# A change to a kernel

A Trainium2 kernel in raw Bass. Each change is traced through the code before it is run; then its result is given, and at the end why.

## The inputs

From the reference program:

~~~python
D_MODEL = 1024
BATCH = 1
SEQ = 512
DEPTH = 2
N_EVEN = (DEPTH + 1) // 2
N_ODD = DEPTH // 2
POOL_WINDOWS = (2, 4, 8, 16)
POOL_GROUPS = 4
POOL_WIDTH = D_MODEL // 2
POOL_GDIM = POOL_WIDTH // POOL_GROUPS
SGU_GROUPS = 4
SGU_WIDTH = D_MODEL // 2
SGU_GDIM = SGU_WIDTH // SGU_GROUPS
SGU_CHUNK = 128
EVEN_IN = POOL_WIDTH + 2 * SGU_WIDTH
EVEN_MIX = POOL_WIDTH + SGU_WIDTH
NSA_HEADS = 8
NSA_KV_GROUPS = 2
NSA_HPG = NSA_HEADS // NSA_KV_GROUPS
NSA_HEAD_DIM = 64
NSA_WIDTH = NSA_HEADS * NSA_HEAD_DIM
NSA_KV_WIDTH = NSA_KV_GROUPS * NSA_HEAD_DIM
CMP_BLOCK = 32
CMP_STRIDE = 16
CMP_HIDDEN = 128
SEL_BLOCK = 64
SEL_TOPK = 16
WINDOW = 512
Q_BLOCK = 128
FORCE_SCORE = 1.0e4
ROPE_THETA = 500000.0
ROPE_DIM = NSA_HEAD_DIM // 4
RET_HEADS = 4
RET_HEAD_DIM = 128
RET_WIDTH = RET_HEADS * RET_HEAD_DIM
RET_CHUNK = 128
RET_THETA = 10000.0
ODD_IN = NSA_WIDTH + 6 * NSA_KV_WIDTH + 3 * NSA_HEADS + 4 * RET_WIDTH
ODD_MIX = NSA_WIDTH + RET_WIDTH
NEG_INF = -1.0e30
SEG = 128
def setup_inputs(seed=0):
    out = dict(first_inputs(seed))
    for name, value in second_inputs(seed + 1).items():
        if name != "x":
            out[name + "_2"] = value
    return out
def setup_inputs(seed=0):
    import zlib
    import numpy as np
    out = dict(_drawn_inputs(seed))
    spreads = {}
    factors = {'ev_sgu_ln_b': 4.5,
     'od_cmp_k_pos': 8.0,
     'attn_norm_2': 3.878,
     'out_norm_dil_2': 5.611,
     'out_norm_fox_2': 5.974,
     'ffn_norm_2': 7.216,
     'b_router_group_2': 8.0,
     'b_router_expert_2': 8.0,
     'final_norm_2': 2.728}
    for name, (base, spread) in spreads.items():
        noise = np.random.default_rng([zlib.crc32(name.encode()), seed]).standard_normal(out[name].shape)
        drawn = base * np.exp(spread * noise) if base else spread * noise
        out[name] = __import__('jax').numpy.asarray(drawn.astype(out[name].dtype))
    for name, factor in factors.items():
        out[name] = (out[name] * factor).astype(out[name].dtype)
    return out
~~~

## The kernel

This version passes the check below. Parts that the changes do not touch are left out, as marked.

~~~python
import numpy as np
from contextlib import ExitStack
import concourse.bass as bass
from concourse import mybir
fp32 = mybir.dt.float32
fp32r = mybir.dt.float32r
bf16 = mybir.dt.bfloat16
i32 = mybir.dt.int32
ALU = mybir.AluOpType
ACT = mybir.ActivationFunctionType
AX = mybir.AxisListType
P = 128
D = 1024
T = 512
MT = T // P
KT = D // P
# ... lines 17 to 19 left out
OD = 3352
W2 = 3080
DH = 64
NH = 8
RH, RD = 4, 128
# ... lines 25 to 33 stand in the diff
RQ_, RK_, RV_, RG_ = 1304, 1816, 2328, 2840
QA_, KA_, VA_, QF_, KF_, VF_, FP_ = 0, 512, 1024, 1536, 2048, 2560, 3072
TW = 640
class Chain:
    def __init__(self, eng, sem, base=0):
        self.eng, self.sem, self.n = eng, sem, base
    def add(self, ins):
        ins.then_inc(self.sem, 1)
        self.n = self.n + 1
    def wait(self):
# ... lines 44 to 50 stand in the diff
        def sb(name, shape, dt=fp32):
            return ctx.enter_context(nc.sbuf_tensor(name, shape, dt))
        def sem(name):
            return ctx.enter_context(nc.semaphore(name))
        OPS_AT = -(-nc.sbuf_base // 32) * 32
        RING_AT = OPS_AT + 4 * 2 * KT * T
        sb("arena", [P, 2 * KT * T + 3 * WR])
        OPS = nc.alloc_sbuf_tensor_at("OPS", [P, 2 * KT, T], fp32, offset=OPS_AT)
        OPS_R = nc.alloc_sbuf_tensor_at("OPS_R", [P, 2 * KT, T], fp32r, offset=OPS_AT)
        RING = nc.alloc_sbuf_tensor_at("RING", [P, 3 * WR], fp32, offset=RING_AT)
        RING_R = nc.alloc_sbuf_tensor_at("RING_R", [P, 3 * WR], fp32r, offset=RING_AT)
        HT = OPS[:, 0:KT]
        HTH, HTL = OPS_R[:, 0:KT], OPS_R[:, KT:2 * KT]
        BIAS = OPS[:, KT:KT + NH]
        X = sb("X", [P, MT, D])
        Y = sb("Y", [P, MT, D])
        Z = sb("Z", [P, MT * OD])
        ST = sb("ST", [P, 2112])
        WK = sb("WK", [P, 3072])
        PR = WK[:, 0:1024].rearrange("p (s n) -> p s n", s=2)
        SBI = WK[:, 1024:2048].rearrange("p (s n) -> p s n", s=2)
        PTS = WK[:, 2048:3072].rearrange("p (s k n) -> p s k n", s=2, k=4)
        SIL = WK[:, 0:1536].rearrange("p (s n) -> p s n", s=3)
        RAW = WK[:, 2048:3072].rearrange("p (s n) -> p s n", s=2)
        GP = sb("GP", [P, 2, D])
        ident = sb("ident", [P, P])
# ... lines 77 to 79 left out
        causal_b = sb("causal_b", [P, P], bf16)
        cmask_b = sb("cmask_b", [P, MT, NC + 1], bf16)
        gains = sb("gains", [P, 7, KT])
# ... lines 83 to 89 stand in the diff
        ring_full = [sem(f"ring_full{i}") for i in range(3)]
        s_whi = sem("weights_high")
# ... lines 92 to 95 left out
        def ring_slot(n):
            return RING[:, (n % 3) * WR:(n % 3 + 1) * WR]
# ... lines 98 to 105 left out
        def split_chunk(eng, name, n, it=0):
            c, o = chunks[n], (n % 3) * WR
            raw, high = slice(o, o + c["words"]), slice(o + HW, o + HW + c["words"])
            if name == "act":
                eng.wait_ge(ring_full[n % 3], it * 32 + c["value"])
                nc.scalar.activation(RING_R[:, high], RING[:, raw], ACT.Copy).then_inc(s_whi, 1)
            else:
                eng.wait_ge(s_whi, it * 3 + c["splits"])
                nc.vector.tensor_tensor(RING_R[:, raw], RING[:, raw], RING_R[:, high].bitcast(fp32), ALU.subtract).then_inc(s_wlo, 1)
# ... lines 115 to 119 left out
        def wait_split(eng, n, it=0):
# ... lines 121 to 128 left out
        def load_chunk(eng, n):
# ... lines 130 to 132 left out
            for dst, src in chunks[n]["loads"]:
                eng.dma_start(dst, src).then_inc(ring_full[n % 3], 16)
# ... lines 135 to 143 left out
        class Norm:
# ... lines 145 to 157 left out
            def act(self, act):
                np_ = len(self.parts)
                def stats(m):
                    act.wait_ge(self.ready[0], self.ready[1](m))
                    for i, (c0, c1) in enumerate(self.parts):
# ... lines 163 to 166 left out
                        nc.scalar.activation(stat[:, 16 + 8 * i + m:17 + 8 * i + m], stat[:, 8 * i + m:8 * i + m + 1],
                                             ACT.Sqrt, bias=stat[:, 60:61], scale=1.0 / (c1 - c0)).then_inc(self.stats.sem, 1)
# ... lines 169 to 185 left out
            def place(self, t, u):
                m, hf = u // 2, u % 2
                return t[:, 4 * hf:4 * hf + 4, m * P:(m + 1) * P]
            def dve(self, dve):
                np_ = len(self.parts)
                for m in range(MT):
                    if self.normed:
                        self.reciprocals(dve, m)
                        for i, (c0, c1) in enumerate(self.parts):
# ... lines 195 to 201 stand in the diff
                self.evac(dve, MT - 1)
            def reciprocals(self, dve, m):
# ... lines 204 to 211 left out
            def evac(self, dve, m):
                for hf in range(2):
                    u = 2 * m + hf
                    dve.wait_ge(*self.tr.at(u + 1))
                    dst = RAW[:, hf, :].rearrange("p (a b) -> p a b", a=4) if self.split else self.place(HT, u)
# ... lines 217 to 220 left out
                    if self.gain is None:
                        nc.vector.tensor_copy(dst, src).then_inc(done, 1)
                    else:
                        g = gains[:, self.gain, 4 * hf:4 * hf + 4].unsqueeze(2).to_broadcast([P, 4, P])
                        nc.vector.tensor_tensor(dst, src, g, ALU.mult).then_inc(done, 1)
                for u in range(2 * m, 2 * m + 2 if self.split else 0):
                    dve.wait_ge(*self.hi.at(u + 1))
                    nc.vector.tensor_tensor(self.place(HTL, u), RAW[:, u % 2, :].rearrange("p (a b) -> p a b", a=4),
                                            self.place(HTH, u).bitcast(fp32), ALU.subtract).then_inc(self.ht.sem, 1)
# ... lines 230 to 245 left out
        class Proj:
            def __init__(self, name, norm, w, width, dst, fn):
# ... lines 248 to 252 left out
                for j, (c0, c1) in enumerate(self.cols):
                    wd = c1 - c0
# ... lines 255 to 268 left out
            def pe(self, pe):
                for j, (c0, c1) in enumerate(self.cols):
                    wd = c1 - c0
# ... lines 272 to 288 left out
            def wait_cols(self, eng, n):
                for e in ("act", "dve"):
                    eng.wait_ge(*self.out[e].at(sum(w[0] == e for w in self.who[:MT * n])))
# ... lines 292 to 312 left out
        class Down:
# ... lines 314 to 354 left out
            def split_hidden(self, eng, name, j):
# ... lines 356 to 361 left out
                else:
                    eng.wait_ge(*self.xhi.at(j + 1))
                    nc.vector.tensor_tensor(HTL[:, o:o + 2, :], z, HTH[:, o:o + 2, :].bitcast(fp32), ALU.subtract).then_inc(self.xlo.sem, 1)
# ... lines 365 to 371 left out
            def act(self, act):
# ... lines 373 to 375 left out
                for m in range(MT):
# ... lines 377 to 380 left out
                    nc.scalar.activation(stat[:, 16 + m:17 + m], stat[:, m:m + 1], ACT.Sqrt,
                                         bias=stat[:, 60:61], scale=1.0 / D).then_inc(self.st.sem, 1)
# ... lines 383 to 665 left out
        def angles_dve(dve):
# ... lines 667 to 679 left out
            c1 = 6.28125
# ... lines 681 to 851 left out
        class Attention:
# ... lines 853 to 869 left out
            def pe(self, pe):
                us, NU = self.units, self.NU
                def scores(it, u):
# ... lines 873 to 878 left out
                    if x["mask"] is not None:
                        mask, c0 = x["mask"]
                        nc_ = nc.tensor.matmul(PB[:, u % 2, c0:w], ident_b[:], mask, start=False, stop=True)
                    nc_.then_inc(self.qk, 1)
                def turned(it, u):
                    x = us[u]
                    pe.wait_ge(self.ex, it * NU + u + 1)
                    w = x["w"]
                    for b in range((w + P - 1) // P):
                        bw = min(P, w - b * P)
                        t = nc.tensor.transpose(PB[0:bw, 2 + u % 2, b * P:(b + 1) * P],
                                                PR[:, u % 2, b * P:b * P + bw], ident[:])
                    t.then_inc(self.tr, 1)
# ... lines 892 to 905 left out
                with pe.Fori(0, self.pairs) as it:
                    ns = len(self.staged)
                    pe.wait_ge(self.stg, it * self.n_pool + self.n_qk)
                    for k, (src, dst, scale) in enumerate(self.staged):
                        if k >= 2:
                            pe.wait_ge(self.te, it * ns + k - 1)
                        rows = src.shape[2]
# ... lines 913 to 947 left out
            def out_T(self, eng, it, u):
# ... lines 949 to 951 left out
                rows = min(w, P)
                n = (w + P - 1) // P
                src = PB[0:rows, 2 + u % 2, 0:n * P]
                dst = PTS[0:rows, u % 2, 0:n, :].rearrange("p a b -> p (a b)")
# ... lines 956 to 959 left out
            def dve(self, dve):
# ... lines 961 to 974 left out
                def add_out(it, u, cnt):
# ... lines 976 to 978 left out
                    def step(ins):
                        cnt[0] += 1
                        ins.then_inc(self.sc, 1)
                        dve.wait_ge(self.sc, it * ns_ + cnt[0])
# ... lines 983 to 1030 left out
        def nsa_pool(pool):
            pool.wait_ge(t_o, RH + 1)
            with pool.Fori(0, 4) as it:
                pool.wait_ge(nsa.tm, it * 2)
                for g in range(2):
                    nc.gpsimd.tensor_copy(stv(g, DH), Zo[:, :, bass.ds(it * DH + g * 4 * DH, DH)]).then_inc(nsa.stg, 1)
# ... lines 1037 to 1044 left out
        def nsa_keys_act(act):
            for k, dst in enumerate(ksT + kwT):
                act.wait_ge(k_mm, k + 1)
                nc.scalar.activation(dst, PB[0:DH, k, :], ACT.Copy).then_inc(k_ev, 1)
        n_y1 = Norm("y1", Y, (nsa.oe, lambda m: 2 + nsa.pairs * nsa.NU), [(0, D)], normed=False)
        d_od = Down("od_out", KT, a["od_w_out"][0], 2, lambda eng, k: eng.wait_ge(*n_y1.ready_tile(MT - 1)))
# ... lines 1051 to 1070 left out
        def forget_dve(dve):
# ... lines 1072 to 1075 left out
            ch.wait()
            ch.add(nc.vector.tensor_scalar(lt[:, 0], lf[:], -1.0, None, ALU.mult))
            ch.wait()
# ... lines 1079 to 1081 left out
            ch.wait()
# ... lines 1083 to 1110 left out
        def bias_dve(dve):
            dve.wait_ge(b_mm, 1)
            for k, (c0, c1) in enumerate(((0, 512), (512, TW))):
                nc.vector.tensor_tensor(brow[:, c0:c1], PB[0:NH, 6 + k, 0:c1 - c0], badd[:, c0:c1], ALU.add).then_inc(b_sb, 1)
# ... lines 1115 to 1119 left out
        def bias_turn_dve(dve):
            dve.wait_ge(*p_2.mm.at((MT + 1) * len(p_2.cols)))
            dve.wait_ge(b_ld, 32)
            for half in range(2):
                nc.vector.tensor_copy(BIAS[:, 4 * half:4 * half + 4, :], bias_raw[half][:, :, T - 1::-1]).then_inc(b_rev, 1)
        STG = sb("STG", [P, 12 * 264 - 2112])
# ... lines 1126 to 1147 left out
        def two_pool(pool):
# ... lines 1149 to 1156 left out
            with pool.Fori(0, 4) as it:
                def z(base, p):
                    return Z2[:, :, bass.ds(it * 2 * DH + (p * DH + base), DH)]
                for p in range(2):
                    h = lambda k: c8[:, k, :, bass.ds(it * 2 + p, 1)]
                    for k, src in enumerate((QA_, KA_, QF_, KF_)):
                        dst = st2(6 * p + k, DH + 2 if k in (2, 3) else DH)
                        nc.gpsimd.tensor_copy(dst[:, :, 0:DH], z(src, p)).then_inc(two.stg, 1)
# ... lines 1165 to 1172 left out
        n_y2 = Norm("y2", Y, (two.oe, lambda m: 2 + two.pairs * two.NU), [(0, 512), (512, D)], gain=5)
        d_2 = Down("out2", KT, a["w_out_2"][0], None, lambda eng, k: eng.wait_ge(*n_y2.ready_tile(MT - 1)))
        n6 = Norm("n6", X, d_2.ready(), [(0, D)], rows=GP[:, 0, :], split=False)
        o_ = [0]
        Zr = lambda words: (Z[:, o_[0]:o_[0] + words], o_.__setitem__(0, o_[0] + words))[0]
        wrt = Zr(KT * 36).rearrange("p (k n) -> p k n", k=KT)
# ... lines 1179 to 1185 stand in the diff
        sel, se_t = L(EG), L(EG)
        oh1, oh2 = L(EG), L(EG)
        v1, v2, w1_, w2_, pm = L(1), L(1), L(1), L(1), L(1)
        a1, a2, aa = L(NE), L(NE), L(NE)
        rank, t32 = L(NE), L(NE)
        cnt_ = Zr(NE)
        nblk = Zr(NE)
        bend, bst, t32b = Zr(NE), Zr(NE), Zr(NE)
# ... lines 1194 to 1207 stand in the diff
        q_ex = sem("router_exp")
        q_rk = sem("router_rank_mm")
        q_oh = sem("router_onehot")
        q_id = sem("router_index_mm")
        q_done = sem("router_done")
        s_h2 = sem("h2_rows_stored")
# ... lines 1214 to 1220 stand in the diff
                    t = nc.tensor.matmul(PB[:, 4, m * 36:(m + 1) * 36], HT[:, k, m * P:(m + 1) * P], wrt[:, k, :],
                                         start=(k == 0), stop=(k == KT - 1))
            t.then_inc(q_mm, 1)
            pe.wait_ge(q_done, 1)
            for m in range(MT):
                for j in range(m + 1):
                    t = nc.tensor.matmul(PB[:, 5, m * NE:(m + 1) * NE], strict if j == m else ones[:], aa[:, j, :],
                                         start=(j == 0), stop=(j == m))
            t.then_inc(q_rk, 1)
            for j in range(MT):
                t = nc.tensor.matmul(PB[:, 6, 0:NE], ones[:], aa[:, j, :], start=(j == 0), stop=(j == MT - 1))
# ... lines 1232 to 1238 stand in the diff
            nc.scalar.activation(g_t, g_t, ACT.Exp).then_inc(q_ex, 1)
            act.wait_ge(q_ch, ROUTER_V)
# ... lines 1241 to 1247 stand in the diff
                ch.wait() if ch.n else None
                ch.add(nc.vector.tensor_tensor(o, x, y, op))
            def ts(o, x, s1, s2, op0, op1=None):
                ch.wait()
                ch.add(nc.vector.tensor_scalar(o, x, s1, s2, op0, op1) if op1 is not None
                       else nc.vector.tensor_scalar(o, x, s1, None, op0))
            def red(o, x, op):
                ch.wait()
                ch.add(nc.vector.tensor_reduce(o, x, AX.X, op))
# ... lines 1257 to 1266 left out
            ch.wait()
# ... lines 1268 to 1287 left out
            ch.wait()
            nc.vector.tensor_tensor(aa, a1, a2, ALU.add).then_inc(q_done, 1)
            dve.wait_ge(q_ex, 2)
            ts(w1_, w2_, 1.0, None, ALU.add)
            ch.wait()
            ch.add(nc.vector.reciprocal(w1_, w1_))
            tt(w2_, w2_, w1_, ALU.mult)
            tt(w1_, w1_, g1, ALU.mult)
            tt(w2_, w2_, g1, ALU.mult)
            dve.wait_ge(q_rk, 2)
            ch.wait()
# ... lines 1299 to 1331 stand in the diff
                tt(pm, pm, sl, ALU.add)
                for m in range(MT):
                    if n >= 2:
# ... lines 1335 to 1366 stand in the diff
        m_si = sem("expert_silu")
        m_h = sem("expert_hidden")
        m_ht = sem("hidden_T_mm")
# ... lines 1370 to 1514 stand in the diff
        l_st = sem("last_std")
# ... lines 1516 to 1527 stand in the diff
                for k, r in enumerate((R1, R2)):
                    nc.gpsimd.indirect_dma_start(
                        r[:, m % 2, :], None, slot_dram[:, :],
                        bass.IndirectOffsetOnAxis(ap=si[:, k, m:m + 1], axis=0)).then_inc(l_g[m % 2], 16)
# ... lines 1532 to 1546 left out
        def last_act(act):
            for m in range(MT):
# ... lines 1549 to 1552 left out
                nc.scalar.activation(stat[:, 16 + m:17 + m], stat[:, m:m + 1], ACT.Sqrt, bias=stat[:, 60:61],
                                     scale=1.0 / D).then_inc(l_st, 1)
# ... lines 1555 to 1558 left out
        def _(sp):
            sp.dma_start(ident[:], a["c_ident"]).then_inc(s_const, 16)
            sp.dma_start(X[:], a["x"][0].rearrange("(m p) n -> p m n", p=P)).then_inc(s_x, 16)
            for n in range(3):
                load_chunk(sp, n)
            for n in range(3, len(chunks)):
                load_chunk(sp, n)
            moe_sync(sp)
            for m in range(MT):
                sp.wait_ge(l_y, m + 1)
                sp.dma_start(out_v[:, m, :], Y[:, m, :]).then_inc(s_out, 16)
            sp.wait_ge(s_out, 16 * MT)
# ... lines 1571 to 1577 stand in the diff
                                   a["attn_norm_2"][0])):
                pool.dma_start(gains[:, i, :], v.rearrange("(k p) -> p k", p=P), allow_slow_non_contiguous=True
# ... lines 1580 to 1585 left out
            for dst, src in ((poolA, a["c_poolA"]), (poolB, a["c_poolB"]),
# ... lines 1587 to 1592 left out
                pool.dma_start(dst, src, allow_slow_non_contiguous=True).then_inc(s_ev, 16)
            load_gain(pool, 0)
            load_gain(pool, 1)
            for dst, src in ((posi[:], a["positions"][0].rearrange("(m p) -> p m", p=P)),
# ... lines 1597 to 1601 left out
                pool.dma_start(dst, src, allow_slow_non_contiguous=True).then_inc(s_od, 16)
            for dst, src in ((bfr[:], a["b_forget_2"].to_broadcast([P, NH])), (rb[:], a["rel_bias_2"])):
                pool.dma_start(dst, src, allow_slow_non_contiguous=True).then_inc(s_2, 16)
# ... lines 1605 to 1608 left out
            pool.dma_start(gnr, a["od_ret_gn_g"].to_broadcast([P, 512])).then_inc(s_ret, 16)
# ... lines 1610 to 1614 left out
            for dst, src in ((ohot, a["c_onehot"]), (badd, a["c_badd"].to_broadcast([NH, TW]))):
                pool.dma_start(dst, src, allow_slow_non_contiguous=True).then_inc(s_2b, 16)
# ... lines 1617 to 1623 left out
            load_gain(pool, 5)
            pool.wait_ge(*n5.ready_tile(MT - 1))
# ... lines 1626 to 1639 stand in the diff
            moe_pool(pool)
            last_pool(pool)
# ... lines 1642 to 1747 left out
def shape_constants():
# ... lines 1749 to 1766 left out
    tq = np.arange(MT)[None, :] * P + p
# ... lines 1768 to 1770 left out
    cm[:, :, :NC] = np.where(np.arange(NC) * CS + CB - 1 <= tq[:, :, None], 0, -BIG)
    k["c_cmask"] = cm
    dist = np.arange(TW) - (P - 1)
    d = np.maximum(dist, 1).astype(f)
    large = 16 + (np.log(d / f(16)) / f(np.log(2048 / 16)) * f(16)).astype(np.int32)
    bucket = np.where(dist < 16, np.maximum(dist, 0), np.minimum(large, 31))
    ok = dist >= 0
# ... lines 1778 to 1790 stand in the diff
    from concourse.bass_utils import run_bass_kernel_spmd
    nc = bacc.Bacc("TRN2", target_bir_lowering=False, num_devices=1)
    arrays = {n: np.ascontiguousarray(v) for n, v in inputs.items()}
    arrays.update(shape_constants())
    aps = {n: nc.dram_tensor("in_" + n, v.shape, mybir.dt.from_np(v.dtype), kind="ExternalInput").ap()
           for n, v in arrays.items()}
    out = nc.dram_tensor("out_x", (1, T, D), fp32, kind="ExternalOutput").ap()
# ... lines 1798 to 1800 left out
~~~

## The check

Each version is built for the chip and then run in the instruction-level simulator with its race detector on. The run must end, and the outputs must be finite and agree with the reference within bounds. A version can fail by a data race, a semaphore race, a deadlock, NaN or inf, wrong values, a read of memory that it has not written, or a refusal by the build. The simulator fills memory that was never written with NaN and refuses most reads of bytes that still belong to an earlier tile.

## Change 1, to the kernel above

~~~diff
--- before.py
+++ after.py
@@ -25,9 +25,12 @@
 NC, CB, CS = 31, 32, 16
 NE, DE = 32, 256
 NG, EG = 4, 8
-NO = 2 * T // P - 1
+HB = 64
+NO = 16
 NB = NE + NO
-assert NB % 3 == 0
+NPAIR = NB // 2
+NSTEP = NPAIR
+SKIP = 8192.0
 WR = 4096
 BIG = 1.0e30
 QC, KC_, VC_, KS_, VS_, KW_, VW_, GT_ = 0, 512, 640, 768, 896, 1024, 1152, 1280
@@ -44,7 +47,7 @@
         self.eng.wait_ge(self.sem, self.n)
 def program(nc, a, out):
     h2_dram = nc.dram_tensor("h2_rows", [T, D], fp32).ap()
-    slot_dram = nc.dram_tensor("expert_rows", [NB * P, D], fp32).ap()
+    slot_dram = nc.dram_tensor("expert_rows", [NB * HB, D], fp32).ap()
     bias_dram = nc.dram_tensor("distance_bias", [NH, TW], fp32).ap()
     ctx = ExitStack()
     with ctx:
@@ -83,7 +86,6 @@
         stat = sb("stat", [P, 64])
         PB = ctx.enter_context(nc.psum_tensor("PB", [P, 8, 512], fp32))
         s_const = sem("const_loaded")
-        idle = sb("idle", [P, 2])
         s_gain_n1 = sem("first_gain_loaded")
         s_gains = sem("gains_loaded")
         s_x = sem("x_loaded")
@@ -195,7 +197,9 @@
                             if self.rows is not None:
                                 dve.wait_ge(*self.rec.at(m * np_ + i + 1))
                                 r = stat[:, 32 + 8 * i + m:33 + 8 * i + m]
-                                nc.vector.scalar_tensor_tensor(Y[:, m, c0:c1], self.src[:, m, c0:c1], r, self.rows,
+                                turned = lambda x: x.rearrange("q (p k) -> q p k", k=KT)
+                                nc.vector.scalar_tensor_tensor(Y[:, m, c0:c1].rearrange("q (k p) -> q p k", k=KT),
+                                                               turned(self.src[:, m, c0:c1]), r, turned(self.rows),
                                                                ALU.mult, ALU.mult).then_inc(self.xn.sem, 1)
                     if m >= 1:
                         self.evac(dve, m - 1)
@@ -1179,7 +1183,9 @@
         brt = Zr(36)
         strict = Zr(P)
         o_io = o_[0]
-        io128, io40, tokid, pri = Zr(P), Zr(NB), Zr(MT), Zr(EG)
+        io128, iopair, tokid, pri = Zr(P), Zr(NPAIR), Zr(MT), Zr(EG)
+        io64, pair128, io7, iob, pidx = Zr(NE), Zr(NPAIR), Zr(7), Zr(NO), Zr(1)
+        n_io = o_[0] - o_io
         lg = Zr(MT * 36).rearrange("p (m n) -> p m n", m=MT)
         L = lambda n: Zr(MT * n).rearrange("p (m n) -> p m n", m=MT)
         gm, g_oh, g_t, g1 = L(1), L(4), L(4), L(1)
@@ -1194,14 +1200,14 @@
         slot1, slot2 = L(1), L(1)
         blk_ = L(1)
         si = sb("slot_i", [P, 2, MT], i32)
-        idxf = Zr(NB)
-        idxi = sb("idx_i", [P, NB + 2], i32)
+        idxi = sb("idx_i", [P, NPAIR], i32)
+        idxv = Zr(NPAIR)
+        cnt7 = Zr(7 * NE).rearrange("p (e j) -> p e j", j=7)
         bex = Zr(NO * NE).rearrange("p (b e) -> p b e", e=NE)
         bexs = Zr(NO)
-        bexi = sb("block_expert", [P, NB], i32)
+        widx = sb("weight_rows", [P, NO], i32)
         ohp = Zr(2 * P).rearrange("p (s n) -> p s n", s=2)
-        ohb = Zr(2 * NB).rearrange("p (s n) -> p s n", s=2)
-        moe0 = o_[0]
+        ohb = Zr(2 * NPAIR).rearrange("p (s n) -> p s n", s=2)
         s_rc = sem("router_consts")
         q_mm = sem("router_logits_mm")
         q_ch = sem("router_chain")
@@ -1214,7 +1220,7 @@
         def bc(x, n):
             return x.to_broadcast([P, MT, n])
         def router_pe(pe):
-            pe.wait_ge(s_rc, 16 * 7)
+            pe.wait_ge(s_rc, 16 * 6)
             pe.wait_ge(*n6.ready_tile(MT - 1))
             for m in range(MT):
                 for k in range(KT):
@@ -1232,7 +1238,7 @@
             t.then_inc(q_rk, 1)
             for n in range(2 * MT):
                 pe.wait_ge(q_oh, 2 * (n + 1))
-                nc.tensor.matmul(PB[:, 7, 0:NB], ohp[:, n % 2, :], ohb[:, n % 2, :], start=(n == 0), stop=(n == 2 * MT - 1)
+                nc.tensor.matmul(PB[:, 7, 0:NPAIR], ohp[:, n % 2, :], ohb[:, n % 2, :], start=(n == 0), stop=(n == 2 * MT - 1)
                                  ).then_inc(q_id, 1)
         def router_act(act):
             act.wait_ge(q_ch, 3)
@@ -1241,7 +1247,7 @@
             nc.scalar.activation(w2_, w2_, ACT.Exp).then_inc(q_ex, 1)
         ROUTER_V = 31
         def router_dve(dve):
-            dve.wait_ge(s_rc, 16 * 7)
+            dve.wait_ge(s_rc, 16 * 6)
             dve.wait_ge(q_mm, 1)
             ch = Chain(dve, q_ch)
             def tt(o, x, y, op):
@@ -1299,33 +1305,28 @@
             ch.add(nc.vector.tensor_copy(cnt_, PB[:, 6, 0:NE]))
             ch.wait()
             ch.add(nc.vector.tensor_copy(rank, PB[:, 5, 0:MT * NE].rearrange("p (m n) -> p m n", m=MT)))
-            ts(nblk, cnt_, float(P), None, ALU.is_gt)
-            for j in range(2, MT):
-                ts(t32b, cnt_, float(j * P), None, ALU.is_gt)
-                tt(nblk, nblk, t32b, ALU.add)
+            tt(cnt7, cnt_.unsqueeze(2).to_broadcast([P, NE, 7]), io7.unsqueeze(1).to_broadcast([P, NE, 7]), ALU.is_gt)
+            red(nblk, cnt7, ALU.add)
             ts(t32b, nblk, 0.0, None, ALU.mult)
             ch.wait()
             ch.add(nc.vector.tensor_tensor_scan(bend, nblk, t32b, 0.0, ALU.add, ALU.add))
             tt(bst, bend, nblk, ALU.subtract)
-            tt(bex, bend.unsqueeze(1).to_broadcast([P, NO, NE]), io40[:, 0:NO].unsqueeze(2).to_broadcast([P, NO, NE]), ALU.is_le)
+            tt(bex, bend.unsqueeze(1).to_broadcast([P, NO, NE]), iob.unsqueeze(2).to_broadcast([P, NO, NE]), ALU.is_le)
             red(bexs, bex, ALU.add)
-            ts(bexs, bexs, float(NE - 1), None, ALU.min)
-            ch.wait()
-            ch.add(nc.vector.tensor_copy(bexi[:, NE:NB], bexs))
-            ch.add(nc.vector.tensor_copy(bexi[:, 0:NE], io40[:, 0:NE]))
-            ts(bst, bst, float(NE - 1), float(P), ALU.add, ALU.mult)
-            tt(bst, bst, io40x[:, 0:NE], ALU.subtract)
-            ts(t32, rank, float(P), None, ALU.is_ge)
+            ts(widx[:], bexs, float(P), pidx, ALU.mult, ALU.add)
+            ts(bst, bst, float(NE - 1), float(HB), ALU.add, ALU.mult)
+            tt(bst, bst, io64, ALU.subtract)
+            ts(t32, rank, float(HB), None, ALU.is_ge)
             tt(t32, t32, bst.unsqueeze(1).to_broadcast([P, MT, NE]), ALU.mult)
             tt(rank, rank, t32, ALU.add)
-            tt(rank, rank, io40x[:, 0:NE].unsqueeze(1).to_broadcast([P, MT, NE]), ALU.add)
+            tt(rank, rank, io64.unsqueeze(1).to_broadcast([P, MT, NE]), ALU.add)
             n = 0
             for k, (as_, sl) in enumerate(((a1, slot1), (a2, slot2))):
                 tt(t32, rank, as_, ALU.mult)
                 red(sl, t32, ALU.add)
                 ch.wait()
                 ch.add(nc.vector.tensor_copy(si[:, k, :], sl.rearrange("p m a -> p (m a)")))
-                tt(bex2, bc(sl, NB), io40x.unsqueeze(1).to_broadcast([P, MT, NB]), ALU.is_ge)
+                tt(bex2, bc(sl, NPAIR), pair128.unsqueeze(1).to_broadcast([P, MT, NPAIR]), ALU.is_ge)
                 red(blk_, bex2, ALU.add)
                 ts(blk_, blk_, 1.0, None, ALU.subtract)
                 ts(pm, blk_, -float(P), None, ALU.mult)
@@ -1335,32 +1336,35 @@
                         dve.wait_ge(q_id, n - 1)
                     ch.wait()
                     nc.vector.tensor_scalar(ohp[:, n % 2, :], io128, pm[:, m, :], None, ALU.is_equal).then_inc(q_oh, 1)
-                    nc.vector.tensor_scalar(ohb[:, n % 2, :], io40, blk_[:, m, :], tokid[:, m:m + 1], ALU.is_equal, ALU.mult
+                    nc.vector.tensor_scalar(ohb[:, n % 2, :], iopair, blk_[:, m, :], tokid[:, m:m + 1], ALU.is_equal, ALU.mult
                                             ).then_inc(q_oh, 1)
                     n += 1
             dve.wait_ge(q_id, 2 * MT)
-            ch.add(nc.vector.memset(idxi[:, NB:NB + 2], 0))
-            nc.vector.tensor_copy(idxi[:, 0:NB], PB[:, 7, 0:NB]).then_inc(q_done, 1)
+            ch.add(nc.vector.tensor_scalar(idxv, PB[:, 7, 0:NPAIR], 0.0, SKIP, ALU.is_equal, ALU.mult))
             ch.wait()
-            dve.wait_ge(q_done, 2)
-        bex2 = Zr(MT * NB).rearrange("p (m b) -> p m b", m=MT)
-        io40x = Zr(NB)
-        moe0 = o_[0]
-        Xg = Z[:, moe0:moe0 + 3 * D].rearrange("p (s n) -> p s n", s=3)
-        XgT = Y[:].rearrange("p m n -> p (m n)")[:, 0:3 * D].rearrange("p (s k n) -> p s k n", s=3, k=KT)
-        Ob = [ST[:, 0:D], ST[:, D:2 * D], Z[:, moe0 + 3 * D:moe0 + 4 * D]]
-        Hs, Hh, HhT = [WK[:, i * 768:(i + 1) * 768].rearrange("p (s n) -> p s n", s=3) for i in range(3)]
-        assert moe0 + 4 * D <= MT * OD, moe0
-        idc = sb("idx_col", [P, 3], i32)
-        ht_flat = HT.rearrange("p k n -> p (k n)")
-        bias_flat = BIAS.rearrange("p k n -> p (k n)")
-        EGU = [RING[:, 0:4096], RING[:, 4096:8192], ht_flat]
-        EDW = [RING[:, 8192:10240], RING[:, 10240:12288], bias_flat[:, 0:2048]]
+            nc.vector.scalar_tensor_tensor(idxi[:], PB[:, 7, 0:NPAIR], -1.0, idxv, ALU.add, ALU.add).then_inc(q_done, 1)
+        bex2 = Zr(MT * NPAIR).rearrange("p (m b) -> p m b", m=MT)
+        GU_WORDS, D_WORDS = 2 * 2 * KT * DE, 2 * 2 * D
+        arena_ops = OPS[:].rearrange("p k n -> p (k n)")
+        moe_gu = [RING[:, 0:GU_WORDS], arena_ops, Zr(GU_WORDS)]
+        moe_gu = [x.rearrange("p (b t k n) -> p b t k n", b=2, t=2, k=KT) for x in moe_gu]
+        moe_d = [RING[:, GU_WORDS:GU_WORDS + D_WORDS], Y[:].rearrange("p m n -> p (m n)")]
+        moe_d = [x.rearrange("p (b j n) -> p b j n", b=2, j=2) for x in moe_d]
+        Xg = Zr(2 * D).rearrange("p (s n) -> p s n", s=2)
+        assert o_[0] <= MT * OD, o_[0]
+        XgT = WK[:, 0:2 * D].rearrange("p (s k n) -> p s k n", s=2, k=KT)
+        Hs, Hh = [WK[:, 2 * D + i * 512:2 * D + (i + 1) * 512].rearrange("p (s n) -> p s n", s=2) for i in range(2)]
+        HhT = STG[:, 0:512].rearrange("p (s j n) -> p s j n", s=2, j=2)
+        Ob = [ST[:, 0:D], ST[:, D:2 * D]]
+        pair_of = [p for i in range(NPAIR // 3) for p in (2 * i, 2 * i + 1, NE // 2 + i)]
+        step_of = {p: s for s, p in enumerate(pair_of)}
+        def gu_buffer(s):
+            return 2 if s % 3 == 2 else pair_of[s] % 2
         m_w = [sem(f"expert_gate_up_w{s}") for s in range(3)]
-        m_wd = [sem(f"expert_down_w{s}") for s in range(3)]
-        m_idle = sem("idle_steps")
-        m_ix = sem("block_index")
-        m_g = [sem(f"rows_gathered{s}") for s in range(3)]
+        m_wd = [sem(f"expert_down_w{s}") for s in range(2)]
+        m_wo = sem("overflow_down_w")
+        m_z = sem("rows_cleared")
+        m_g = [sem(f"rows_gathered{s}") for s in range(2)]
         m_t = sem("rows_T_mm")
         m_te = sem("rows_T")
         m_gu = sem("gate_up_mm")
@@ -1370,145 +1374,162 @@
         m_he = sem("hidden_T")
         m_d = sem("expert_down_mm")
         m_od = sem("rows_out")
-        m_st = [sem(f"rows_stored{s}") for s in range(3)]
-        LOOPS = NB // 3 - 1
+        m_st = [sem(f"rows_stored{s}") for s in range(2)]
+        w_rows = [a[w][0].rearrange("e (p k) n -> (e p) (k n)", p=P)
+                  for w in ("w_expert_gate_2", "w_expert_up_2", "w_expert_down_2")]
         def moe_sync(sp):
-            def load_gu(s, e):
-                gu = EGU[s].rearrange("p (k t n) -> p k t n", k=KT, t=2)
-                for t, w in enumerate(("w_expert_gate_2", "w_expert_up_2")):
-                    sp.dma_start(gu[:, :, t, :], a[w][0][e].rearrange("a (k p) n -> p (a k) n", p=P)).then_inc(m_w[s], 16)
-            def load_d(s, e):
-                sp.dma_start(EDW[s].rearrange("p (k n) -> p k n", k=2),
-                             a["w_expert_down_2"][0][e].rearrange("a (k p) n -> p (a k) n", p=P)).then_inc(m_wd[s], 16)
+            def load_gate_up(p):
+                for b in range(2):
+                    rows = slice((2 * p + b) * P, (2 * p + b + 1) * P)
+                    for t in range(2):
+                        sp.dma_start(moe_gu[p % 2][:, b, t].rearrange("p k n -> p (k n)"), w_rows[t][rows, :]
+                                     ).then_inc(m_w[p % 2], 16)
+            def load_down(p):
+                s = step_of[p]
+                for b in range(2):
+                    rows = slice((2 * p + b) * P, (2 * p + b + 1) * P)
+                    sp.dma_start(moe_d[s % 2][:, b].rearrange("p j n -> p (j n)"), w_rows[2][rows, :]
+                                 ).then_inc(m_wd[s % 2], 16)
             n = len(chunks)
             for c in range(n - 3, n):
                 s, v = chunks[c]["done"]
                 sp.wait_ge(s, v)
-            for s in range(3):
-                if s == 2:
-                    sp.wait_ge(q_mm, 1)
-                load_gu(s, slice(s, s + 1))
-                load_d(s, slice(s, s + 1))
-            sp.wait_ge(q_done, 2)
-            with sp.Fori(0, LOOPS) as it:
-                for s in range(3):
-                    e = sp.value_load(bexi[0:1, bass.ds(it * 3 + (3 + s), 1)], min_val=0, max_val=NE - 1)
-                    sp.wait_ge(m_gu, it * 3 + (s + 1))
-                    load_gu(s, bass.ds(e, 1))
-                    sp.wait_ge(m_d, it * 6 + (2 * s + 2))
-                    load_d(s, bass.ds(e, 1))
+            load_gate_up(0)
+            load_down(0)
+            sp.wait_ge(q_mm, 1)
+            load_gate_up(1)
+            sp.wait_ge(s_h2, 16 * MT)
+            load_down(1)
+            for i in range(1, NE // 4):
+                for p in (2 * i, 2 * i + 1):
+                    sp.wait_ge(m_gu, step_of[p - 2] + 1)
+                    load_gate_up(p)
+                for p in (2 * i, 2 * i + 1):
+                    sp.wait_ge(m_d, 2 * (step_of[p] - 1))
+                    load_down(p)
+        def moe_clear(pool):
+            nc.gpsimd.memset(Xg, 0.0).then_inc(m_z, 1)
         def moe_pool(pool):
+            pool.wait_ge(m_z, 1)
             pool.wait_ge(s_h2, 16 * MT)
-            pool.sem_inc(m_idle, 1)
-            with pool.Fori(0, NB // 3) as it:
-                for s in range(3):
-                    pool.wait_ge(m_ix, it * 3 + (s + 1))
-                    pool.wait_ge(m_idle, it * 3 + (s + 1))
-                    nc.gpsimd.tensor_tensor(idle[:, 0:1], idle[:, 1:2], idle[:, 1:2], ALU.mult).then_inc(m_idle, 1)
+            pool.wait_ge(q_done, 2)
+            for s in range(NSTEP + 2):
+                if s >= 2:
+                    pool.wait_ge(m_t, 2 * (s - 1))
+                if s < NSTEP:
                     nc.gpsimd.indirect_dma_start(
-                        Xg[:, s, :], None, h2_dram[:, :],
-                        bass.IndirectOffsetOnAxis(ap=idc[:, s:s + 1], axis=0)).then_inc(m_g[s], 16)
+                        Xg[:, s % 2, :], None, h2_dram[:, :],
+                        bass.IndirectOffsetOnAxis(ap=idxi[:, pair_of[s]:pair_of[s] + 1], axis=0),
+                        bounds_check=T - 1, oob_is_err=False).then_inc(m_g[s % 2], 16)
+                if s % 3 == 1 and s >= 4:
+                    i, so = s // 3 - 1, s - 2
+                    if i:
+                        pool.wait_ge(m_gu, so - 2)
+                    for b in range(2):
+                        for t in range(2):
+                            nc.gpsimd.indirect_dma_start(
+                                moe_gu[2][:, b, t].rearrange("p k n -> p (k n)"), None, w_rows[t],
+                                bass.IndirectOffsetOnAxis(ap=widx[:, 2 * i + b:2 * i + b + 1], axis=0),
+                                bounds_check=NE * P - 1, oob_is_err=False).then_inc(m_w[2], 16)
+                    pool.wait_ge(m_d, 2 * (so - 1))
+                    for b in range(2):
+                        nc.gpsimd.indirect_dma_start(
+                            moe_d[so % 2][:, b].rearrange("p j n -> p (j n)"), None, w_rows[2],
+                            bass.IndirectOffsetOnAxis(ap=widx[:, 2 * i + b:2 * i + b + 1], axis=0),
+                            bounds_check=NE * P - 1, oob_is_err=False).then_inc(m_wo, 16)
         def moe_pe(pe):
-            def turn_rows(it, s):
-                if not (isinstance(it, int) and 3 * it + s == 0):
-                    pe.wait_ge(m_te, it * 6 + 2 * s)
-                pe.wait_ge(m_g[s % 3], it * 16 + 16 * (s // 3 + 1))
+            def turn_rows(s):
+                if s:
+                    pe.wait_ge(m_te, 2 * s)
+                pe.wait_ge(m_g[s % 2], 16 * (s // 2 + 1))
                 for hf in range(2):
                     for k in range(4):
                         t = nc.tensor.transpose(PB[:, hf, k * P:(k + 1) * P],
-                                                Xg[:, s % 3, (4 * hf + k) * P:(4 * hf + k + 1) * P], ident[:])
+                                                Xg[:, s % 2, (4 * hf + k) * P:(4 * hf + k + 1) * P], ident[:])
                     t.then_inc(m_t, 1)
-            def gate_up(it, s):
-                pe.wait_ge(m_te, it * 6 + (2 * s + 2))
-                pe.wait_ge(m_w[s % 3], it * 32 + 32 * (s // 3 + 1))
-                gu = EGU[s % 3].rearrange("p (k n) -> p k n", k=KT)
+            def gate_up(s):
+                g = gu_buffer(s)
+                pe.wait_ge(m_te, 2 * s + 2)
+                pe.wait_ge(m_w[g], 64 * (s // 3 + 1 if g == 2 else pair_of[s] // 2 + 1))
                 for k in range(KT):
-                    t = nc.tensor.matmul(PB[:, 2 + s % 3, :], XgT[:, s % 3, k, :], gu[:, k, :], start=(k == 0), stop=(k == KT - 1))
+                    for b in range(2):
+                        h = slice(b * HB, (b + 1) * HB)
+                        t = nc.tensor.matmul(PB[h, 2 + s % 2, :], XgT[:, s % 2, k, h], moe_gu[g][:, b, :, k, :],
+                                             start=(k == 0), stop=(k == KT - 1))
                 t.then_inc(m_gu, 1)
-            def turn_hidden(it, s):
-                pe.wait_ge(m_h, it * 3 + (s + 1))
+            def turn_hidden(s):
+                pe.wait_ge(m_h, s + 1)
                 for j in range(2):
-                    t = nc.tensor.transpose(PB[:, 5, j * P:(j + 1) * P], Hh[:, s, j * P:(j + 1) * P], ident[:])
+                    t = nc.tensor.transpose(PB[:, 4 + s % 2, j * P:(j + 1) * P], Hh[:, s % 2, j * P:(j + 1) * P], ident[:])
                 t.then_inc(m_ht, 1)
-            def down(it, s):
-                pe.wait_ge(m_he, it * 3 + (s + 1))
-                pe.wait_ge(m_wd[s], it * 16 + 16)
-                pe.wait_ge(m_od, it * 6 + (2 * s + 2))
-                wd = EDW[s].rearrange("p (k n) -> p k n", k=2)
+            def down(s):
+                pe.wait_ge(m_he, s + 1)
+                if s % 3 == 2:
+                    pe.wait_ge(m_wo, 32 * (s // 3 + 1))
+                else:
+                    pe.wait_ge(m_wd[s % 2], 32 * sum(x % 3 != 2 for x in range(s % 2, s + 1, 2)))
+                if s:
+                    pe.wait_ge(m_od, 2 * s)
                 for hf in range(2):
                     for j in range(2):
-                        t = nc.tensor.matmul(PB[:, 6 + hf, :], HhT[:, s, j * P:(j + 1) * P], wd[:, j, hf * 512:(hf + 1) * 512],
-                                             start=(j == 0), stop=(j == 1))
+                        for b in range(2):
+                            h = slice(b * HB, (b + 1) * HB)
+                            t = nc.tensor.matmul(PB[h, 6 + hf, :], HhT[:, s % 2, j, h],
+                                                 moe_d[s % 2][:, b, j, hf * 512:(hf + 1) * 512],
+                                                 start=(j == 0), stop=(j == 1))
                     t.then_inc(m_d, 1)
-            def step(it, s, turn=True, gu=True):
-                if turn:
-                    turn_rows(it, s + 2)
-                turn_hidden(it, s)
-                if gu:
-                    gate_up(it, s + 1)
-                down(it, s)
-            turn_rows(0, 0)
-            turn_rows(0, 1)
-            gate_up(0, 0)
-            with pe.Fori(0, LOOPS) as it:
-                for s in range(3):
-                    step(it, s)
-            for s in range(3):
-                step(LOOPS, s, turn=(s < 1), gu=(s < 2))
+            turn_rows(0)
+            turn_rows(1)
+            gate_up(0)
+            for s in range(NSTEP):
+                if s + 2 < NSTEP:
+                    turn_rows(s + 2)
+                turn_hidden(s)
+                if s + 1 < NSTEP:
+                    gate_up(s + 1)
+                down(s)
         def moe_act(act):
-            def silu(it, s):
-                act.wait_ge(m_gu, it * 3 + (s + 1))
-                nc.scalar.activation(Hs[:, s % 3, :], PB[:, 2 + s % 3, 0:256], ACT.Silu).then_inc(m_si, 1)
-            def store(it, s):
-                act.wait_ge(m_od, it * 6 + (2 * s + 4))
-                act.dma_start(slot_dram[bass.ds(it * (3 * P) + s * P, P), :], Ob[s]).then_inc(m_st[s], 16)
-            silu(0, 0)
-            with act.Fori(0, LOOPS) as it:
-                for s in range(3):
-                    silu(it, s + 1)
-                    store(it, s)
-            for s in range(3):
-                if s < 2:
-                    silu(LOOPS, s + 1)
-                store(LOOPS, s)
+            def silu(s):
+                act.wait_ge(m_gu, s + 1)
+                nc.scalar.activation(Hs[:, s % 2, :], PB[:, 2 + s % 2, 0:DE], ACT.Silu).then_inc(m_si, 1)
+            def store(s):
+                act.wait_ge(m_od, 2 * s + 2)
+                act.dma_start(slot_dram[pair_of[s] * P:(pair_of[s] + 1) * P, :], Ob[s % 2]).then_inc(m_st[s % 2], 16)
+            silu(0)
+            for s in range(NSTEP):
+                if s + 1 < NSTEP:
+                    silu(s + 1)
+                store(s)
         def moe_dve(dve):
-            dve.sem_inc(m_od, 2)
-            for s in range(3):
-                dve.sem_inc(m_st[s], 16)
-                nc.vector.tensor_copy(idc[:, s:s + 1], idxi[:, s:s + 1]).then_inc(m_ix, 1)
-            def rows_T(it, s, index=True):
+            def rows_T(s):
                 for hf in range(2):
-                    dve.wait_ge(m_t, it * 6 + (2 * s + hf + 1))
-                    nc.vector.tensor_copy(XgT[:, s % 3, 4 * hf:4 * hf + 4, :].rearrange("p k n -> p (k n)"), PB[:, hf, :]
+                    dve.wait_ge(m_t, 2 * s + hf + 1)
+                    nc.vector.tensor_copy(XgT[:, s % 2, 4 * hf:4 * hf + 4, :].rearrange("p k n -> p (k n)"), PB[:, hf, :]
                                           ).then_inc(m_te, 1)
-                if index:
-                    nc.vector.tensor_copy(idc[:, s % 3:s % 3 + 1], idxi[:, bass.ds(it * 3 + (s + 3), 1)]).then_inc(m_ix, 1)
-            def hidden_T(it, s):
-                dve.wait_ge(m_ht, it * 3 + (s + 1))
-                nc.vector.tensor_copy(HhT[:, s, :], PB[:, 5, 0:256]).then_inc(m_he, 1)
-            def hidden(it, s):
-                dve.wait_ge(m_si, it * 3 + (s + 1))
-                nc.vector.tensor_tensor(Hh[:, s % 3, :], PB[:, 2 + s % 3, 256:512], Hs[:, s % 3, :], ALU.mult).then_inc(m_h, 1)
-            def rows_out(it, s):
-                dve.wait_ge(m_st[s], it * 16 + 16)
+            def hidden_T(s):
+                dve.wait_ge(m_ht, s + 1)
+                nc.vector.tensor_copy(HhT[:, s % 2].rearrange("p j n -> p (j n)"), PB[:, 4 + s % 2, 0:DE]).then_inc(m_he, 1)
+            def hidden(s):
+                dve.wait_ge(m_si, s + 1)
+                f = lambda x: x.rearrange("q (p j) -> q p j", j=2)
+                nc.vector.tensor_tensor(Hh[:, s % 2, :].rearrange("q (j p) -> q p j", j=2), f(PB[:, 2 + s % 2, DE:2 * DE]),
+                                        f(Hs[:, s % 2, :]), ALU.mult).then_inc(m_h, 1)
+            def rows_out(s):
+                if s >= 2:
+                    dve.wait_ge(m_st[s % 2], 16 * (s // 2))
                 for hf in range(2):
-                    dve.wait_ge(m_d, it * 6 + (2 * s + hf + 1))
-                    nc.vector.tensor_copy(Ob[s][:, hf * 512:(hf + 1) * 512], PB[:, 6 + hf, :]).then_inc(m_od, 1)
-            def step(it, s, turn=True, gu=True, index=True):
-                if turn:
-                    rows_T(it, s + 2, index)
-                hidden_T(it, s)
-                if gu:
-                    hidden(it, s + 1)
-                rows_out(it, s)
-            rows_T(0, 0)
-            rows_T(0, 1)
-            hidden(0, 0)
-            with dve.Fori(0, LOOPS) as it:
-                for s in range(3):
-                    step(it, s)
-            for s in range(3):
-                step(LOOPS, s, turn=(s < 1), gu=(s < 2), index=False)
+                    dve.wait_ge(m_d, 2 * s + hf + 1)
+                    nc.vector.tensor_copy(Ob[s % 2][:, hf * 512:(hf + 1) * 512], PB[:, 6 + hf, :]).then_inc(m_od, 1)
+            rows_T(0)
+            rows_T(1)
+            hidden(0)
+            for s in range(NSTEP):
+                if s + 2 < NSTEP:
+                    rows_T(s + 2)
+                hidden_T(s)
+                if s + 1 < NSTEP:
+                    hidden(s + 1)
+                rows_out(s)
         l_g = [sem("token_rows0"), sem("token_rows1")]
         l_a = sem("last_add")
         l_sq = sem("last_square")
@@ -1516,12 +1537,12 @@
         l_r = sem("last_rstd")
         l_y = sem("last_y")
         s_out = sem("out_stored")
-        R1 = Z[:, moe0:moe0 + 2 * D].rearrange("p (s n) -> p s n", s=2)
-        R2 = Z[:, moe0 + 2 * D:moe0 + 4 * D].rearrange("p (s n) -> p s n", s=2)
+        R1 = RING[:, 0:2 * D].rearrange("p (s n) -> p s n", s=2)
+        R2 = RING[:, 2 * D:4 * D].rearrange("p (s n) -> p s n", s=2)
         def last_pool(pool):
-            for s in range(3):
-                pool.wait_ge(m_st[s], 16 + 16 * (NB // 3))
-            pool.wait_ge(m_gu, NB)
+            for s in range(2):
+                pool.wait_ge(m_st[s], 16 * (NSTEP // 2))
+            pool.wait_ge(m_gu, NSTEP)
             for m in range(MT):
                 if m >= 2:
                     pool.wait_ge(l_a, 2 * (m - 1))
@@ -1571,7 +1592,6 @@
         @block.gpsimd
         def _(pool):
             nc.gpsimd.memset(ones[:], 1.0).then_inc(s_init, 1)
-            nc.gpsimd.memset(idle[:], 0.0)
             nc.gpsimd.memset(stat[:, 60:61], 1e-6).then_inc(s_init, 1)
             nc.gpsimd.memset(stat[:, 61:62], 1e-5).then_inc(s_init, 1)
             for i, v in enumerate((a["ln_mix_pre"][0], a["ln_mix_pre"][1], a["ln_ffn_pre"][0], a["ln_ffn_pre"][1],
@@ -1626,14 +1646,14 @@
             load_bias(pool, 1)
             two_pool(pool)
             two.done(pool)
-            for dst, src in ((wrt[:, :, 0:4], a["w_router_group_2"][0].rearrange("(k p) n -> p k n", p=P)),
-                             (wrt[:, :, 4:36], a["w_router_expert_2"][0].rearrange("(k p) n -> p k n", p=P)),
+            for dst, src in ((wrt[:, :, 0:4], a["w_router_group_2"][0].rearrange("(p k) n -> p k n", p=P)),
+                             (wrt[:, :, 4:36], a["w_router_expert_2"][0].rearrange("(p k) n -> p k n", p=P)),
                              (brt[:, 0:4], a["b_router_group_2"].to_broadcast([P, 4])),
                              (brt[:, 4:36], a["b_router_expert_2"].to_broadcast([P, NE])),
                              (strict, a["c_strict"]),
-                             (Z[:, o_io:o_io + P + NB + MT + EG], a["c_iotas"]),
-                             (io40x, a["c_io40x"].to_broadcast([P, NB]))):
+                             (Z[:, o_io:o_io + n_io], a["c_iotas"])):
                 pool.dma_start(dst, src, allow_slow_non_contiguous=True).then_inc(s_rc, 16)
+            moe_clear(pool)
             for m in range(MT):
                 pool.wait_ge(*n6.xn.at(m + 1))
                 pool.dma_start(h2_dram[m * P:(m + 1) * P, :], Y[:, m, :]).then_inc(s_h2, 16)
@@ -1778,13 +1798,10 @@
     count = (dist <= 128) * 1 + (dist % 4 == 0) + (dist % 16 == 0)
     k["c_onehot"] = ((np.arange(32)[:, None] == bucket[None]) & ok & (count > 0)).astype(f)
     k["c_badd"] = np.where(ok & (count > 0), np.log(np.maximum(count, 1)), -BIG).astype(f)[None]
-    io = np.zeros((P, P + NB + MT + EG), f)
-    io[:, :P] = np.arange(P)
-    io[:, P:P + NB] = np.arange(NB)
-    io[:, P + NB:P + NB + MT] = tq
-    io[:, P + NB + MT:] = EG - np.arange(EG)
-    k["c_iotas"] = io
-    k["c_io40x"] = (np.arange(NB) * P).astype(f)[None]
+    each = lambda x: np.broadcast_to(np.asarray(x, f)[None], (P, len(x)))
+    k["c_iotas"] = np.concatenate([
+        each(np.arange(P)), each(np.arange(NPAIR)), tq + 1, each(EG - np.arange(EG)), each(np.arange(NE) * HB),
+        each(np.arange(NPAIR) * P), each((np.arange(7) + 1) * HB), each(np.arange(NO)), p], axis=1).astype(f)
     return k
 def kernel(**inputs):
     import concourse.bacc as bacc
~~~

### Trace

1. Inventory, in diff order.
 - Constants: HB=64, NO=16, NB=48, NPAIR=NSTEP=24.
 - `slot_dram` becomes 3072 rows; `idle` goes.
 - `Norm.dve` writes Y with permuted columns.
 - Iotas are relaid; `cnt7`, `idxv`, `widx` are new; `s_rc` goes to 6 loads.
 - Router block counts, slots, and index matmul into bank 7.
 - Buffers: `moe_gu` on RING, OPS and Z; `moe_d` on RING and Y; Xg in Z; XgT, Hs, Hh in WK; HhT in STG; Ob in ST.
 - All five expert programs are unrolled.
 - R1/R2 move to RING; router weights load as `(p k)`; `moe_clear` is added; host iotas change.

2. Is NO=16 enough? An expert with c rows needs floor((c-1)/64) further blocks for c>0. There are 1024 assignments, so the sum is below 16. `io7` holds 64..448, and c=512 gives 7. `NPAIR // 3` = 8 gives 24 pairs: 0,1,16, 2,3,17, ..., 14,15,23.

3. Column permutation. Y column k*128+p receives source 8p+k. Weight rows `(e p) (k n)` put input row 8p+k on partition p. The transpose of block k puts column k*128+p on partition p, so they agree, and `wrt` in `(p k)` agrees for the router. Hidden: Hh column j*128+p receives 2p+j, matching down rows `(p j)`. Down output columns stay natural. Another Norm using `rows` would be permuted too; the lines printed show only n6, and other constructors are left out.

4. Iotas. n_io = 128+24+4+8+32+24+7+16+1 = 244. The host concatenates the same widths in the same order; `tq` implies `p` is [128,1]. Six DMAs raise `s_rc` to 96, and both waits ask 16*6.

5. Z space in words: 452 before the iotas, 696 after; lg 840; g group 880; sel to oh2 1008; five L(1) 1028; a1..aa 1412; rank, t32 1668; cnt_ to t32b 1828; slots, blk_ 1840; idxv 1864; cnt7 2088; bex 2600; bexs 2616; ohp 2872; ohb 2920; bex2 3016; gate/up 11208; Xg 13256. The limit is 4*3352 = 13408, so the assert holds.

6. Slots. A rank below 64 gives 64e+rank. Rank 64 gives 64 + (bst0+31)*64 = (bst0+32)*64, the first overflow row. The pair is a count of multiples of 128 less 1. `tokid` is token+1; an empty row sums to 0 and becomes -1+8192 = 8191, past T-1. Final reads are one PSUM input plus SBUF `idxv`, legal for VectorE. `ch.wait()` separates them, and the `q_done` increment is on the last. `widx` = expert*128+p; an unused block has expert 32, so at least 4096, skipped by `bounds_check` 4095. Chain counts up to ROUTER_V lie before the altered lines.

7. Do skipped rows read unwritten bytes? Xg is cleared after `two.done(pool)`, and `pool.wait_ge(m_z, 1)` precedes gathers. A skipped gate/up gather leaves Z words 3016..11208, inside the 4*3080 = 12320 words of the last projection (its writes are left out). A skipped down gather leaves earlier expert weights. Resulting rows lie in slots that no token names.

8. Gate/up weights. Buffer 0 is RING 0:8192, after the last three chunks' `done`. Buffer 1 is all of OPS, after `q_mm`, when HT has been read. Pair 2 waits `m_gu` 1 and pair 15 waits step_of[13]+1 = 20. The PE waits 64*(pair//2+1), four DMAs of 16 each. Overflow: s=4,7,...,25 gives so=2,5,...,23; for so=5 the wait is `m_gu` 3, so gate_up(2) is complete.

9. Down weights. Step 3 uses Y and waits `m_d` 4, after down(1). Step 4 uses RING and waits `m_d` 6, after down(2). Pool for so=2 waits `m_d` 2, for so=23 waits 44. PE thresholds: step 3 counts x=1,3, giving 64; step 4 counts x=0,4 (2 is excluded), giving 64. Y's first load waits `s_h2` 64 as well as `q_mm`, so both its storing and its transposing are over. No two loads on one semaphore are in flight across a step being waited for.

10. Can pool and PE deadlock? At s=4 pool needs `m_t` 6 (turn_rows(2), fed at s=2), gathers 4, then needs `m_d` 2. PE trip 0 does turn_rows(2), turn_hidden(0), gate_up(1), down(0), none using the overflow load. Trip 1 needs gather 3, already issued. A middle trip, s=13: `m_t` 24, `m_gu` 9, `m_d` 20, i.e. down(9), whose trip needs rows 11. Last, s=25: `m_t` 48, `m_gu` 21, `m_d` 44, reached in trip 21 with rows 23; gate_up(23) belongs to trip 22. SP's waits also trail: load_down(15) needs `m_d` 42, down(20). No cycle.

11. PSUM reuse. Banks 0,1: turn_rows(s) waits `m_te` 2s, after rows_T(s-1). Banks 2,3: gate_up(s+1) follows turn_hidden(s), whose `m_h` s+1 covers hidden(s-1) and, through `m_si`, the silu. Banks 4,5: down(s-2) waited `m_he` s-1 before turn_hidden(s). Banks 6,7: `m_od` 2s. Router reads of bank 7 end before `q_done` 2, hence before the gather and the first turn_rows.

12. Do the interleaved groups clear each other? Outputs sit on partitions 0:64 and 64:128. The Trainium skill's PSUM page puts the zero region at bank × written quadrants, so `start` for b=1 leaves quadrants 0,1 alone. The skill's TensorE page has outputs starting at 0 or 64 as column tiles and matmuls completing in program order, so an increment on the last matmul covers both halves. The rhs `[P,2,256]` streams 512 columns into a 512-wide output; whether the builder wants equal ranks is not on the page.

13. SBUF reuse. XgT slot s%2: rows_T(s+2) needs transposes issued after gate_up(s). Hh and Hs: hidden(s+1) follows gate_up(s+1), after turn_hidden(s). HhT: hidden_T(s) follows turn_hidden(s), after down(s-1). Ob: `m_st` 16*(s//2) covers store s-2. Xg: `m_t` 2(s-1) covers turn_rows(s-2).

14. Tail. `m_st` ends at 16*12 each. R1/R2 use RING 0:4096, last read by gate_up(21); `m_gu` 24 covers it. Y was last read by down(23), and DVE passed `m_d` 48 before its tail. Removed `m_idle`, `m_ix`, `idc` have no printed reader.

15. Weighing: the counts, layouts and waits all close. The riskiest new access is the overflow weight gather over Z and Y/RING. It is closed by `pool.wait_ge(m_gu, so - 2)` and `pool.wait_ge(m_d, 2 * (so - 1))`. Remaining doubt is the three-dimensional rhs, half-column tiles in the builder, and unseen `rows` users. The forecast is a pass.

Verdict before the run: it passes the check (chance of passing: 82 in 100).

### Result

The version passed the check. It also gave the right result on a Trainium2 chip.

## Why change 1 passed

A near version deadlocked:

~~~text
DeadlockException: Deadlock detected!
simulate(): machine quiescent with 38 timeline(s) still parked — deadlock:
  core 0 I-10066: parked on SemWait { wait: SyncWait { sync_type: semaphore, id: 228, ant_name: Some("rows_gathered0"), wait_mode: sem_ge_imm, wait_value: Some(32), wait_reg: None }, receive_overhead_ns: 29 }
  core 0 I-2187: parked on SemWait { wait: SyncWait { sync_type: semaphore, id: 232, ant_name: Some("gate_up_mm"), wait_mode: sem_ge_imm, wait_value: Some(2), wait_reg: None }, receive_overhead_ns: 8 }
[cut]
~~~

From that version to this one:

~~~diff
--- before.py
+++ after.py
@@ -1363,4 +1363,5 @@
         m_w = [sem(f"expert_gate_up_w{s}") for s in range(3)]
         m_wd = [sem(f"expert_down_w{s}") for s in range(2)]
+        m_wo = sem("overflow_down_w")
         m_z = sem("rows_cleared")
         m_g = [sem(f"rows_gathered{s}") for s in range(2)]
@@ -1413,13 +1414,14 @@
             pool.wait_ge(s_h2, 16 * MT)
             pool.wait_ge(q_done, 2)
-            for s in range(NSTEP):
+            for s in range(NSTEP + 2):
                 if s >= 2:
                     pool.wait_ge(m_t, 2 * (s - 1))
-                nc.gpsimd.indirect_dma_start(
-                    Xg[:, s % 2, :], None, h2_dram[:, :],
-                    bass.IndirectOffsetOnAxis(ap=idxi[:, pair_of[s]:pair_of[s] + 1], axis=0),
-                    bounds_check=T - 1, oob_is_err=False).then_inc(m_g[s % 2], 16)
-                if s % 3 == 1:
-                    i, so = s // 3, s + 1
+                if s < NSTEP:
+                    nc.gpsimd.indirect_dma_start(
+                        Xg[:, s % 2, :], None, h2_dram[:, :],
+                        bass.IndirectOffsetOnAxis(ap=idxi[:, pair_of[s]:pair_of[s] + 1], axis=0),
+                        bounds_check=T - 1, oob_is_err=False).then_inc(m_g[s % 2], 16)
+                if s % 3 == 1 and s >= 4:
+                    i, so = s // 3 - 1, s - 2
                     if i:
                         pool.wait_ge(m_gu, so - 2)
@@ -1435,5 +1437,5 @@
                             moe_d[so % 2][:, b].rearrange("p j n -> p (j n)"), None, w_rows[2],
                             bass.IndirectOffsetOnAxis(ap=widx[:, 2 * i + b:2 * i + b + 1], axis=0),
-                            bounds_check=NE * P - 1, oob_is_err=False).then_inc(m_wd[so % 2], 16)
+                            bounds_check=NE * P - 1, oob_is_err=False).then_inc(m_wo, 16)
         def moe_pe(pe):
             def turn_rows(s):
@@ -1463,5 +1465,8 @@
             def down(s):
                 pe.wait_ge(m_he, s + 1)
-                pe.wait_ge(m_wd[s % 2], 32 * (s // 2 + 1))
+                if s % 3 == 2:
+                    pe.wait_ge(m_wo, 32 * (s // 3 + 1))
+                else:
+                    pe.wait_ge(m_wd[s % 2], 32 * sum(x % 3 != 2 for x in range(s % 2, s + 1, 2)))
                 if s:
                     pe.wait_ge(m_od, 2 * s)
~~~

The easiest place to break is `moe_pool`, one in-order program that gathers token rows and also waits on the PE before loading overflow down weights. The code rule: any gather that `down(so - 2)` depends on must precede `pool.wait_ge(m_d, 2 * (so - 1))`. PE trip so-2 runs `turn_rows(so)` before `down(so - 2)`.

The line that keeps it right is `i, so = s // 3 - 1, s - 2`, with the loop run to `NSTEP + 2`. At s=4, gathers 0 to 4 are already issued when the pool waits `m_d` 2. At s=25 all 24 are issued when it waits 44.

The near version had `i, so = s // 3, s + 1`. At s=1 it waited `m_d` 2, `down(0)`, before issuing gather 2. The PE's trip 0 reaches `turn_rows(2)` first, which waits `rows_gathered0` at 32. That is the first parked wait in the message; the pool's own wait is likely in the cut part. The parked `gate_up_mm` at 2 follows, since `gate_up(1)` comes after `turn_rows(2)`; likely it is `silu(1)` or the load of pair 3.

The separate `m_wo` and its counts are not needed to explain this deadlock.

The trace in hindsight. The forecast was right. Step 10 decided it. Recounted: so=2, 11 and 23 give `m_d` 2, 20 and 44, reached in PE trips 0, 9 and 21, which need rows 2, 11 and 23; each gather is issued earlier. Step 10 did not mention that trip 1's `gate_up(2)` needs the overflow gate/up load; that load follows only `m_t` 6, met in trip 0. 

The result settles step 15's doubt about the three-dimensional rhs and half-column outputs. Step 3's unseen `rows` users and step 7's projection writes rested on left-out lines; the pass shows no harm from either. The chip run also gave the right result.

To carry over. When one in-order queue both feeds a consumer and waits for that consumer's progress before refilling a buffer, list every feed the consumer needs to reach the awaited count, and check that each is issued before the wait, at the first trip and the last.
